# A change to a kernel

A Trainium2 kernel in raw Bass. Each change is traced through the code before it is run; then its result is given, and at the end why.

## The inputs

From the reference program:

~~~python
D_MODEL = 2048
BATCH = 1
SEQ = 256
DEPTH = 1
DEC_BATCH = 8
DEC_SEQ = 1
PAST_LEN = 2048
PAGE_SIZE = 128
D_MIX = D_MODEL
D_HGRN = D_MIX // 2
HGRN_DK = 128
HGRN_DV = 128
HGRN_HEADS = D_HGRN // HGRN_DV
D_FORGET = HGRN_HEADS * HGRN_DK
D_POOL = D_MIX - D_HGRN
POOL_WINDOWS = (2, 4, 8, 16)
N_POOL = len(POOL_WINDOWS)
D_PG = D_POOL // N_POOL
POOL_BUF = max(POOL_WINDOWS) - 1
D_IN = 2 * D_FORGET + 2 * D_HGRN + D_POOL
D_FF = -(-(8 * D_MODEL) // (3 * 256)) * 256
PLE_DIM = 256
CHUNK = 16
EPS = 1e-6
kernel_name = "hymba_hgrn2_multiscale_pool_decoder"
_drawn_inputs = setup_inputs
def setup_inputs(seed: int = 0) -> dict:
    key = jax.random.key(seed)
    ks = jax.random.split(key, 20)
    f32 = jnp.float32
    def nrm(k, shape, scale):
        return jax.random.normal(k, shape, f32) * scale
    def gain(k, shape):
        return 1.0 + 0.02 * jax.random.normal(k, shape, f32)
    return {
        'x_prompt': nrm(ks[0], (BATCH, SEQ, D_MODEL), 1.0),
        'x_sample': nrm(ks[1], (DEC_BATCH, DEC_SEQ, D_MODEL), 1.0),
        'state_hgrn': nrm(ks[2], (DEPTH, DEC_BATCH, HGRN_HEADS, HGRN_DK, HGRN_DV), 0.5),
        'state_pool': nrm(ks[3], (DEPTH, DEC_BATCH, POOL_BUF, D_POOL), 1.0),
        'p_prompt': nrm(ks[4], (DEPTH, BATCH, SEQ, PLE_DIM), 1.0),
        'p_sample': nrm(ks[5], (DEPTH, DEC_BATCH, DEC_SEQ, PLE_DIM), 1.0),
        'g_mix': gain(ks[6], (DEPTH, D_MODEL)),
        'w_in': nrm(ks[7], (DEPTH, D_MODEL, D_IN), D_MODEL ** -0.5),
        'lb_logits': nrm(ks[8], (DEPTH, D_FORGET), 0.5),
        'g_head': gain(ks[9], (DEPTH, HGRN_DV)),
        'w_pool': nrm(ks[10], (DEPTH, N_POOL, D_PG, D_PG), D_PG ** -0.5),
        'pool_scale': gain(ks[11], (DEPTH, D_POOL)),
        'w_out': nrm(ks[12], (DEPTH, D_MIX, D_MODEL), D_MIX ** -0.5),
        'g_ffn': gain(ks[13], (DEPTH, D_MODEL)),
        'w_gate_up': nrm(ks[14], (DEPTH, D_MODEL, 2 * D_FF), D_MODEL ** -0.5),
        'w_down': nrm(ks[15], (DEPTH, D_FF, D_MODEL), D_FF ** -0.5),
        'w_ple': nrm(ks[16], (DEPTH, PLE_DIM, D_MODEL), PLE_DIM ** -0.5),
        'g_ple': gain(ks[17], (DEPTH, D_MODEL)),
        'w_ple_gate': nrm(ks[18], (DEPTH, D_MODEL, D_MODEL), D_MODEL ** -0.5),
        'g_final': gain(ks[19], (D_MODEL,)),
    }
def setup_inputs(seed=0):
    import zlib
    import numpy as np
    out = dict(_drawn_inputs(seed))
    spreads = {}
    factors = {'g_head': 7.106, 'pool_scale': 5.444, 'g_ffn': 4.746, 'g_ple': 7.438, 'g_final': 2.91}
    for name, (base, spread) in spreads.items():
        noise = np.random.default_rng([zlib.crc32(name.encode()), seed]).standard_normal(out[name].shape)
        drawn = base * np.exp(spread * noise) if base else spread * noise
        out[name] = __import__('jax').numpy.asarray(drawn.astype(out[name].dtype))
    for name, factor in factors.items():
        out[name] = (out[name] * factor).astype(out[name].dtype)
    return out
~~~

## The kernel

This version passes the check below. Parts that the changes do not touch are left out, as marked.

~~~python
from contextlib import ExitStack
import numpy as np
import concourse.bass as bass
from concourse import mybir
ALU = mybir.AluOpType
ACT = mybir.ActivationFunctionType
F32 = mybir.dt.float32
F16 = mybir.dt.float16
U8 = mybir.dt.uint8
P = 128
D = 2048
KT = D // P
SEQ = 256
NSAMP = 8
TOK = SEQ + NSAMP
HEADS = 8
DK = 128
PAIRS = HEADS // 2
# ... lines 19 to 22 left out
DFF = 5632
# ... lines 24 to 26 left out
COLS = 512
BLOCK_KT = 2
TPG = COLS // P
RAW_SLOTS = 4
HL_SLOTS = 8
AHEAD = 4
WSCALE = 1024.0
NSCALE = 8.0
HSCALE = 0.25
C_N = 1.0 / (WSCALE * NSCALE)
C_FFN = C_N
# ... lines 38 to 42 left out
            ("pool_scale", 8), ("lb_logits", 8), ("g_head", 1))
VEC_AT = {}
for _name, _n in VEC_ROWS:
    VEC_AT[_name] = (sum(n for _, n in VEC_ROWS[:len(VEC_AT)]), _n)
# ... lines 47 to 53 stand in the diff
        self.b0 = prev.b_end if prev else 0
        self.v0 = prev.v_end if prev else 0
        self.t0 = prev.t_end if prev else 0
        self.a0 = prev.a_end if prev else 0
        self.l0 = list(prev.l_end) if prev else [0] * RAW_SLOTS
        self.b_end = self.b0 + groups * bpg
# ... lines 60 to 66 stand in the diff
        return i * self.bpg + (self.b0 + j)
    def raw_slot(self, j):
        return (self.v0 + j) % RAW_SLOTS
    def hl_slot(self, j):
        return (self.v0 + j) % HL_SLOTS
    def landed(self, i, j):
        s = self.raw_slot(j)
        own = sum(self.raw_slot(k) == s for k in range(j + 1))
        return i * (self.per[s] * self.dmas) + (self.l0[s] + own * self.dmas)
    def padded(self, i):
        return self.vstep != self.bpg or (self.after_pad and isinstance(i, int) and i == 0)
    def raw_before(self, i, j):
        return 2 if self.padded(i) and j < 2 else RAW_SLOTS
    def hl_before(self, i, j):
        return 6 if self.padded(i) and j < 6 else HL_SLOTS
    def tile(self, i, n, j=0):
        return (j * TPG if self.closed else i * TPG) + (self.t0 + n)
    def one_tile(self, i):
        return self.narrow and isinstance(i, int) and i == self.groups - 1
    def tile_done(self, i, n, j=0):
        if self.one_tile(i):
            return "used", self.block(i, 2 * n + 1) + 1
        if n == TPG - 1:
            return "used", self.block(i, j if self.closed else self.bpg - 1) + 1
        return "acc_done", (j if self.closed else i) * (TPG - 1) + (self.a0 + n + 1)
# ... lines 92 to 94 left out
for _ in range(OUT_GROUPS - 1):
    S_OUT_O.append(Stage(S_OUT_O[-1] if S_OUT_O else S_IN, 1, 4))
S_POOL = Stage(S_OUT_O[-1], 1, 2, closed=True)
S_OUT_O.append(Stage(S_POOL, 1, 4))
# ... lines 99 to 110 stand in the diff
IN_GATED = (0, 1, 3, 4, 6, 7)
IN_BLOCKS = S_IN.b_end
QUAD_AT = (17, 41)
# ... lines 114 to 117 left out
WINDOW_AT = (75, 77, 84, 85)
PD_HI_AT, PD_LO_AT = 86, 88
X_TURN_AT, X_LOAD_AT, PT_AT, CONST_AT = 42, 16, 16, 8
# ... lines 121 to 126 stand in the diff
X_SCALED = 4
MIX_BLOCKS = [(S_IN, b // 8, b % 8) for b in range(IN_BLOCKS)]
MIX_BLOCKS += [(st, 0, j) for st in S_OUT_O[:-1] for j in range(4)]
# ... lines 130 to 134 left out
JOBS = [("xs", "dve"), ("xq", "dve"), ("vec", "dve")]
# ... lines 136 to 143 left out
        elif _r in range(2, 16, 2):
            JOBS += [(f"lv_{_c}_{_r // 2 - 1}", "dve")]
        elif _r in (9, 11):
# ... lines 147 to 149 left out
        elif _r in (18, 19):
            JOBS += [(f"ks_{2 * _c + _r - 18}", "act")]
        elif _r in (20, 21):
# ... lines 153 to 159 left out
        elif _r in (2, 4):
# ... lines 161 to 178 left out
JOB = {name: n for n, (name, _) in enumerate(JOBS)}
JOB_BANKS = 4
# ... lines 181 to 185 left out
def drain_of(name):
    return JOBS[JOB[name]][1], drained_value(JOB[name])
def build(nc, io):
    with ExitStack() as ctx:
        def sb(name, shape, dt=F32):
            return ctx.enter_context(nc.sbuf_tensor(name, shape, dt))
# ... lines 192 to 199 stand in the diff
        big = sb("big", [P, 6 * HEADS * TOK])
        hid = sb("hid", [P, KT * TOK])
        n_hi = nrm[:, 0:KT * TOK // 2].bitcast(F16).rearrange("p (k t) -> p k t", t=TOK)
        n_lo = nrm[:, KT * TOK // 2:].bitcast(F16).rearrange("p (k t) -> p k t", t=TOK)
        m_hi = mix[:, 0:KT * TOK // 2].bitcast(F16).rearrange("p (k t) -> p k t", t=TOK)
# ... lines 205 to 218 left out
        FFW = FT * TOK // 2
        ff_hi = big[:, 0:FFW].bitcast(F16).rearrange("p (k t) -> p k t", t=TOK)
        ff_lo = big[:, FFW:2 * FFW].bitcast(F16).rearrange("p (k t) -> p k t", t=TOK)
        xn_tok = big[:, 0:2 * D].rearrange("p (a d) -> p a d", a=2)
        ple_tok = big[:, 3 * D:3 * D + 2 * PLE].rearrange("p (a d) -> p a d", a=2)
        ple_smp = big[0:NSAMP, 3 * D + 2 * PLE:3 * D + 3 * PLE]
# ... lines 225 to 231 stand in the diff
        pd_hi = big[:, 0:HEADS * TOK // 2].bitcast(F16).rearrange("p (k t) -> p k t", t=TOK)
        pd_lo = big[:, HEADS * TOK // 2:HEADS * TOK].bitcast(F16).rearrange("p (k t) -> p k t", t=TOK)
        scores = mix[:, 0:1536].rearrange("p (a h t) -> p a h t", a=3, h=4)
        k_end_tok = mix[:, 1536:2560].rearrange("p (h a d) -> p h a d", h=4, a=2)
        v_tok = mix[:, 2560:3584].rearrange("p (h a v) -> p h a v", h=4, a=2)
        kv_smp = xe[:, 0:512].bitcast(F16).rearrange("p (s h j d) -> p s h j d", s=2, h=2, j=2)
        buf_tok = xe[0:NSAMP * POOL_BUF, 1024:2048]
        WPAD = 16
        win = [xe[:, 2048 + 544 * n:2592 + 544 * n].rearrange("p (h t) -> p h t", h=2) for n in range(2)]
        u_last = xe[0:POOL_BUF + NSAMP, 3136:4160]
        kv_wide = [xe[:, n:n + 1024].bitcast(F16).rearrange("p (s c r) -> p s c r", s=2, r=32) for n in (3136, 1024)]
# ... lines 243 to 253 stand in the diff
        ident = sb("ident", [P, P])
        ones = sb("ones", [P, P])
        ident16 = sb("ident16", [P, P], F16)
# ... lines 257 to 281 left out
        sq_act, sq_dve = gate_t[:, 3, 0:2], gate_t[:, 3, 8:10]
        xs_sq = mix[:, 0:KT * NSAMP].rearrange("p (k b) -> p k b", b=NSAMP)
        xs_n = mix[:, KT * NSAMP:2 * KT * NSAMP].rearrange("p (k b) -> p k b", b=NSAMP)
        xs_ssq = mix[:, 2 * KT * NSAMP:2 * KT * NSAMP + NSAMP]
# ... lines 286 to 291 stand in the diff
        gate_ready = sem("gate_ready")
        job_done = sem("job_done")
        drained = {"act": sem("drained_act"), "dve": sem("drained_dve")}
        x_in = [sem("x_in0"), sem("x_in1"), sem("x_in_smp")]
        id_in, c_in, v_in, p_in, buf_in = sem("id_in"), sem("c_in"), sem("v_in"), sem("p_in"), sem("buf_in")
        state_in = [sem("state_in0"), sem("state_in1")]
        state_out = [sem("state_out0"), sem("state_out1")]
        stored, buf_stored = sem("stored"), sem("buf_stored")
        const_ready, idle_ready, xq_ready, ns_ready = sem("const_ready"), sem("idle_ready"), sem("xq_ready"), sem("ns_ready")
        xs_ready, ns_hi = sem("xs_ready"), sem("ns_hi")
        x_blk_in, masks_ready, x_ready = sem("x_blk_in"), sem("masks_ready"), sem("x_ready")
        sq_ready, mean_ready, rstd_ready, xn_ready = sem("sq_ready"), sem("mean_ready"), sem("rstd_ready"), sem("xn_ready")
        n_hi_ready, n_ready, n_odd = sem("n_hi_ready"), sem("n_ready"), sem("n_odd")
        q16_ready, s_hi_ready, s_lo_ready = sem("q16_ready"), sem("s_hi_ready"), sem("s_lo_ready")
        lev_ready, tot_ready, zero_ready = sem("lev_ready"), sem("tot_ready"), sem("zero_ready")
        sf_out = sem("sf_out")
        pool_ready, pd_hi_ready, pd_ready = sem("pool_ready"), sem("pd_hi_ready"), sem("pd_ready")
        mix_tmp, mix_hi, mix_ready = sem("mix_tmp"), sem("mix_hi"), sem("mix_ready")
        chain = sem("chain")
        esum_ready, hsq_ready, diag_ready = sem("esum_ready"), sem("hsq_ready"), sem("diag_ready")
        out_chain, ffn_chain, down_chain, gate_chain = (sem(n) for n in ("out_chain", "ffn_chain", "down_chain", "gate_chain"))
        e_rstd, e_ready, osq_ready, kv4_ready, xn_bc, rs_final = sem("e_rstd"), sem("e_ready"), sem("osq_ready"), sem("kv4_ready"), sem("xn_bc"), sem("rs_final")
# ... lines 314 to 319 stand in the diff
        def y_bank(eng, name):
            eng.wait_ge(job_done, job_value(name))
            return wrk[:, JOB[name] % JOB_BANKS, :]
        def y_cols(c):
            return slice(Y_GROUPS[c][0] * P, (Y_GROUPS[c][-1] + 1) * P)
        def wait_tile(eng, st, i, n, j=0):
            name, value = st.tile_done(i, n, j)
            eng.wait_ge(named[name], value)
# ... lines 328 to 330 left out
        w_gu = io["w_gate_up"].rearrange("o (k p) (s n) -> p (o k) s n", p=P, s=2)
        w_pool = io["w_pool"].rearrange("o g (k p) n -> p (o g) k n", p=P)
        block = ctx.enter_context(nc.Block())
        @block.sync
        def _(sp):
            def load(st, i, j, src, first=False):
                if not first:
                    sp.wait_ge(lo_done, st.block(i, j) - st.raw_before(i, j) + 1)
                s = st.raw_slot(j)
                dst = raw[:, s, :]
                if st.dmas == 2:
                    dst = dst.rearrange("p (k s n) -> p k s n", k=BLOCK_KT, s=2)
                    for half in range(2):
                        sp.dma_start(dst[:, :, half, :], src[:, :, half, :]).then_inc(landed[s], 16)
                    return
                if len(src.shape) == 3:
                    dst = dst.rearrange("p (k n) -> p k n", k=src.shape[1])
                elif len(src.shape) == 4:
                    dst = dst.rearrange("p (g k n) -> p g k n", g=src.shape[1], k=src.shape[2])
                sp.dma_start(dst, src).then_inc(landed[s], 16)
            def std(w):
                return lambda i, j: w[:, 2 * j:2 * j + 2, bass.ds(i * COLS, COLS)]
# ... lines 353 to 359 stand in the diff
                for j in range(8):
                    load(S_IN, i, j, std(w_in)(IN_COLS[i], j), first=i == 0 and j < RAW_SLOTS)
            for i, st in enumerate(S_OUT_O):
# ... lines 363 to 365 left out
                for j in range(4):
                    load(st, 0, j, std(w_out)(i, j))
            for i, st in enumerate(S_OUT_P):
                for j in range(4):
# ... lines 370 to 375 stand in the diff
            with sp.Fori(0, S_DOWN.groups) as i:
                for j in range(S_DOWN.bpg):
                    load(S_DOWN, i, j, std(w_down)(i, j))
# ... lines 379 to 397 left out
            sp.wait_ge(state_out[0], 16 * PAIRS)
            sp.wait_ge(state_out[1], 16 * PAIRS)
        @block.gpsimd
        def _(pool):
# ... lines 402 to 404 left out
            for name, n in VEC_ROWS:
                at = VEC_AT[name][0]
                src = io[name].rearrange("a (k p) -> (a k) p", p=P) if name != "g_final" else \
                    io[name].rearrange("(k p) -> k p", p=P)
                pool.dma_start(vec_rows[at:at + n, :], src).then_inc(v_in, 16)
# ... lines 410 to 457 left out
        def _(act):
            def split(st, i, j):
                act.wait_ge(landed[st.raw_slot(j)], 16 * st.landed(i, j))
                b = st.block(i, j)
                if not (isinstance(b, int) and b < HL_SLOTS):
                    act.wait_ge(used, b - st.hl_before(i, j) + 1)
                nc.scalar.activation(hi[:, st.hl_slot(j), :], raw[:, st.raw_slot(j), :], ACT.Copy,
                                     scale=WSCALE).then_inc(hi_done, 1)
            def gates(st, i, ns, c, j=0, reuse=False):
                for n in ns:
                    if reuse:
                        act.wait_ge(acc_free, st.tile(i, n) - (TPG - 1))
                    wait_tile(act, st, i, n, j)
                    if st is S_IN and IN_KIND[i] == "f":
                        head, tail, smp = pieces(gate_t[:, n, :])
                        nc.scalar.activation(head, acc[:, n, 0:P], ACT.Sigmoid, scale=c)
                        nc.scalar.activation(backwards(tail), acc[:, n, P:SEQ], ACT.Sigmoid, scale=c)
                        nc.scalar.activation(smp, acc[:, n, SEQ:TOK], ACT.Sigmoid, scale=c).then_inc(gate_ready, 1)
                        continue
                    nc.scalar.activation(gate_t[:, n, :], acc[:, n, 0:TOK], ACT.Sigmoid, scale=c).then_inc(gate_ready, 1)
            def group(st, i, evac, nxt=None, between=None, done=AHEAD, late=0):
                for j in range(done, st.bpg):
                    split(st, i, j)
                    if between and j == AHEAD + 1:
                        between()
                if nxt is None:
                    for j in range(AHEAD - late):
                        split(st, i + 1, j)
                else:
                    for j in range(min(AHEAD, nxt.bpg)):
                        split(nxt, 0, j)
                evac()
                for j in range(AHEAD - late, AHEAD):
                    split(st, i + 1, j)
# ... lines 492 to 515 left out
            for k in range(KT):
# ... lines 517 to 525 left out
                nc.scalar.activation(n_hi[:, k, 0:SEQ], wrk[:, JOB[f"n1_{k}"] % JOB_BANKS, 0:SEQ], ACT.Copy,
                                     scale=gm8[:, k:k + 1]).then_inc(n_hi_ready, 1)
            def evict_in(i):
# ... lines 529 to 533 left out
                dst = v_all if IN_KIND[i] == "v" else u_all
# ... lines 535 to 619 left out
            def square_h(i):
                for n in range(TPG):
                    act.wait_ge(acc_free, S_OUT_P[i].tile(0, n) + 1)
                    act.wait_ge(out_chain, i * TPG + (n + 1))
                    nc.scalar.activation(gate_t[:, n, :], h_all[:, i * TPG + n, :], ACT.Square).then_inc(hsq_ready, 1)
            for b in range(MIX_END):
# ... lines 626 to 644 left out
                if b == PD_HI_AT:
                    act.wait_ge(pool_ready, len(WINDOWS))
                    act.wait_ge(pd_ready, 1)
                    nc.scalar.activation(pd_hi, pd_all, ACT.Copy, scale=NSCALE).then_inc(pd_hi_ready, 1)
# ... lines 649 to 654 left out
                if b in O_MIX_AT:
                    mix_high(O_MIX_AT.index(b))
            square_h(OUT_GROUPS - 1)
            act.wait_ge(acc_free, S_PLE.t0)
# ... lines 659 to 665 stand in the diff
                        .then_inc(acc_free, 1)
                if j == 0:
                    act.wait_ge(mean_ready, 4)
# ... lines 669 to 681 stand in the diff
                group(S_DOWN, i, lambda: None)
            group(S_DOWN, S_DOWN.groups - 1, lambda: None, S_GATE)
            act.wait_ge(e_ready, KT)
            group(S_GATE, 0, lambda: gates(S_GATE, 0, range(TPG), C_H))
# ... lines 686 to 718 left out
        def _(dve):
            links = [0]
            stt, ts, tt = nc.vector.scalar_tensor_tensor, nc.vector.tensor_scalar, nc.vector.tensor_tensor
# ... lines 722 to 728 left out
            def split(st, i, j):
                dve.wait_ge(hi_done, st.block(i, j) + 1)
                stt(lo[:, st.hl_slot(j), :], raw[:, st.raw_slot(j), :], WSCALE, hi[:, st.hl_slot(j), :],
                    ALU.mult, ALU.subtract).then_inc(lo_done, 1)
            def group(st, i, evac, nxt=None, between=None, done=AHEAD, late=0):
                later = [(st, i, j) for j in range(done, st.bpg)]
                later += [(st, i + 1, j) for j in range(AHEAD - late)] if nxt is None else \
                    [(nxt, 0, j) for j in range(min(AHEAD, nxt.bpg))]
                for n, s in enumerate(later):
                    split(*s)
                    if between:
                        between(n)
                evac()
                for j in range(AHEAD - late, AHEAD):
                    split(st, i + 1, j)
# ... lines 744 to 791 left out
            def v(name):
                at, n = VEC_AT[name]
# ... lines 794 to 823 left out
            def constants():
# ... lines 825 to 828 left out
                for l in range(LEVELS - 2):
                    for a in range(2):
                        at, n = P + 2 * (P - (P >> l)) + a * (64 >> l), 64 >> l
# ... lines 832 to 851 left out
            def evict_in(i):
                if i not in IN_GATED:
                    return
                gate0, at = IN_GATED.index(i) * TPG, TPG * IN_HALF[i]
# ... lines 856 to 871 left out
            def level(c, l):
# ... lines 873 to 882 left out
                for x, first in ((q, 1), (k, 0)):
                    for a in range(2):
                        at, own, other = slice(a * n, (a + 1) * n), first ^ a, 1 - (first ^ a)
# ... lines 886 to 925 left out
            def take_scores(c, l):
# ... lines 927 to 935 left out
                for a in range(2):
                    at = P + 2 * (P - (P >> l)) + a * n
# ... lines 938 to 970 left out
            def window(g):
# ... lines 972 to 975 left out
                dst = win[0]
# ... lines 977 to 979 left out
                while m < w:
                    last, dst = dst, win[n % 2]
# ... lines 982 to 1030 left out
            for b in range(MIX_END):
# ... lines 1032 to 1062 left out
                    drain(nc.vector.tensor_copy(sb_sum[:].rearrange("p k b -> p (k b)"), bank("sb")[:, 0:64]), "sb")
# ... lines 1064 to 1074 left out
                if b == SAMPLE_AT[-1] + 10:
                    dve.wait_ge(drained["dve"], drain_of(f"os_{PAIRS - 1}")[1])
                    tt(o_sq[:], o_smp[:], o_smp[:], ALU.mult).then_inc(osq_ready, 1)
# ... lines 1078 to 1081 left out
                if b == PD_LO_AT:
                    dve.wait_ge(pd_hi_ready, 1)
                    stt(pd_lo, pd_all, NSCALE, pd_hi, ALU.mult, ALU.subtract).then_inc(pd_ready, 1)
# ... lines 1085 to 1093 left out
                if b == OSS_AT:
                    wait_job("oss")
                    link(drain(ts(o_ms[:], bank("oss")[:, 0:64].rearrange("p (h b) -> p h b", b=NSAMP), 1.0 / P,
# ... lines 1097 to 1102 left out
                    ks = slice(2 * (b - X_TURN_AT), 2 * (b - X_TURN_AT) + 2)
                    dve.wait_ge(x_blk_in, 16 * 4 * (SEQ // 32))
                    nc.vector.transpose(h_all[:, ks, 0:SEQ], x_blk[:, ks, :]).then_inc(x_ready, 1)
                if b == POOL_AT + 2:
# ... lines 1107 to 1127 stand in the diff
                    n_part.then_inc(xn_ready, 1)
                    if k == KT - 1:
                        dve.wait_ge(xn_ready, X_SCALED + KT)
                        drain(nc.vector.memset(e_ssq, 0.0), "hb")
# ... lines 1132 to 1150 stand in the diff
                dve.wait_ge(esum_ready, i * 2 + 1)
                tt(e_ssq, e_ssq, e_sq, ALU.add).then_inc(esum_ready, 1)
# ... lines 1153 to 1165 stand in the diff
            nc.vector.memset(h_ssq, 0.0)
            def evac_down(i):
                for n in range(TPG):
                    wait_tile(dve, S_DOWN, i, n)
                    h = tile_of(h_all, i, n)
                    stt(h, acc[:, n, 0:TOK], C_FF, h, ALU.mult, ALU.add).then_inc(acc_free, 1)
                for n in range(TPG):
                    h, nh = tile_of(h_all, i, n), tile_of(n_hi, i, n)
                    dve.wait_ge(acc_free, S_DOWN.tile(i, n) + 1)
                    ts(nh, h, HSCALE, None, ALU.mult).then_inc(down_chain, 1)
                    dve.wait_ge(down_chain, i * TPG + (n + 1))
                    stt(tile_of(n_lo, i, n), h, HSCALE, nh, ALU.mult, ALU.subtract).then_inc(n_ready, 1)
            def scale_e(i, n):
                e = tile_of(e_all, i, n)
                tt(e, e, rstd_bc, ALU.mult).then_inc(e_ready, 1)
# ... lines 1181 to 1183 left out
            group(S_DOWN, last_down, lambda: evac_down(last_down), S_GATE,
                  between=lambda n: scale_e(last_down, n - 4) if 4 <= n < 8 else None)
            def gate_tile(i, n, summed=True):
                dve.wait_ge(gate_ready, i * TPG + (SIG_GATE + n + 1))
                h = tile_of(h_all, i, n)
                stt(tg32[:, 0, :], gate_t[:, n, :], one(g_ple, i, n), tile_of(e_all, i, n),
                    ALU.mult, ALU.mult).then_inc(acc_free, 1)
                dve.wait_ge(acc_free, S_GATE.tile(i, n) + 1)
                tt(h, h, tg32[:, 0, :], ALU.add).then_inc(gate_chain, 1)
                dve.wait_ge(gate_chain, (i * TPG + n) * 3 + 1)
                tt(h_sq, h, h, ALU.mult).then_inc(gate_chain, 1)
                if summed:
                    dve.wait_ge(gate_chain, (i * TPG + n) * 3 + 2)
                    tt(h_ssq, h_ssq, h_sq, ALU.add).then_inc(gate_chain, 1)
# ... lines 1198 to 1200 left out
            at, n = VEC_AT["g_ple"]
# ... lines 1202 to 1250 left out
        def _(pe):
            mm = nc.tensor.matmul
# ... lines 1253 to 1265 left out
            def stream(st, i, x_hi, x_lo, ready=None, layout=None, sigmoid_frees=False, woven=None):
                for j in range(st.bpg):
                    pe.wait_ge(lo_done, st.block(i, j) + 1)
                    if ready:
                        ready(j)
                    small = woven(j) if woven else iter(())
                    narrow = st.one_tile(i)
                    if st is S_IN and j == 0 and i == 0:
                        first_block(small)
                        continue
                    for n in (j // 2,) if narrow else range(TPG):
                        if j == 0 or st.closed or (narrow and j % 2 == 0):
                            t = st.tile(i, n, j)
                            if st is S_IN and IN_KIND[i - 1] == "f":
                                pe.wait_ge(gate_ready, TPG * IN_GATED.index(i - 1) + n + 1)
                            elif sigmoid_frees:
                                pe.wait_ge(gate_ready, t - (S_GATE.t0 - SIG_GATE) - (TPG - 1))
                            elif not (isinstance(t, int) and t < TPG):
                                pe.wait_ge(acc_free, t - (TPG - 1))
                        out = acc[:, n, 0:TOK]
                        for kk in range(8 if narrow else BLOCK_KT):
                            at, kt = layout(j, n, kk) if layout else (kk * COLS + n * P, BLOCK_KT * j + kk)
                            if narrow:
                                at, kt = kk * P, 8 * (j % 2) + kk
                            wh = hi[:, st.hl_slot(j), at:at + P]
                            wl = lo[:, st.hl_slot(j), at:at + P]
                            first = kk == 0 and (j == 0 or st.closed)
                            final = kk == BLOCK_KT - 1 and (j == st.bpg - 1 or st.closed)
                            if narrow:
                                first, final = kk == 0 and j % 2 == 0, kk == 7 and j % 2 == 1
                            mm(out, wh, x_hi[:, kt, :], start=first, stop=False)
                            next(small, None)
                            mm(out, wh, x_lo[:, kt, :], start=False, stop=False)
                            next(small, None)
                            last = mm(out, wl, x_hi[:, kt, :], start=False, stop=final)
                            if narrow:
                                if kk == 7:
                                    last.then_inc(used, 1)
                            elif kk == BLOCK_KT - 1:
                                if n == TPG - 1:
                                    last.then_inc(used, 1)
                                elif final:
                                    last.then_inc(acc_done, 1)
                            next(small, None)
                    for _ in small:
                        pass
# ... lines 1312 to 1373 left out
            def sample_kv(p):
                pe.wait_ge(kv4_ready, p // 2 + 1)
                out = job(f"kv_{p}").bitcast(F16)
                for n in range(8):
                    at = 16 * (p % 2) + 4 * (n % 4)
# ... lines 1379 to 1413 left out
            def level_scores(c, l):
# ... lines 1415 to 1418 left out
                for h in range(4):
                    q = q_all[:, 4 * c + h, 0:SEQ]
                    right = bass.AP(q.tensor, q.offset + size, [list(q.ap[0]), [P - size, 2], [2 * size, P >> (l + 1)], [1, size]])
# ... lines 1422 to 1552 left out
            def out_ready(j):
# ... lines 1554 to 1556 left out
                if j == 2:
                    pe.wait_ge(drained["dve"], drain_of(f"ot_{PAIRS - 1}")[1])
# ... lines 1559 to 1565 left out
            pe.wait_ge(acc_free, S_POOL.t_end)
# ... lines 1567 to 1575 left out
            def sum_h(j):
                if j == 1:
                    token_sums("hs", out_chain, TPG + KT)
                if j == 2:
                    out = job("hb")
                    pe.wait_ge(diag_ready, 1)
                    mm(out[:, 0:SEQ], ones[:], diag, start=True, stop=True)
                    mm(out[:, SEQ:TOK], ones[0:NSAMP, :], diag_smp, start=True, stop=True).then_inc(job_done, 1)
            stream(S_PLE, 0, pt_hi, pt_lo, ready=sum_h, layout=lambda j, n, kk: (kk * COLS + n * P, kk))
# ... lines 1585 to 1592 stand in the diff
            with pe.Fori(0, S_DOWN.groups) as i:
                stream(S_DOWN, i, ff_hi, ff_lo, ready=lambda j: pe.wait_ge(ff_ready, j + 1))
            def y_transposes(c):
# ... lines 1596 to 1609 left out
            stream(S_GATE, 0, n_hi, n_lo, ready=lambda j: pe.wait_ge(n_ready, KT // 2 + 2 * j + 2))
# ... lines 1611 to 1614 left out
            def square_sums(name, src, done):
                out = job(name)
                pe.wait_ge(gate_chain, done)
# ... lines 1618 to 1628 left out
            late = [job(f"yp_3_{a}") for a in range(2)]
# ... lines 1630 to 1642 left out
def _constants():
    s, t = np.arange(P)[:, None], np.arange(P)[None, :]
    masks = [s == t]
    for l in range(LEVELS - 1):
        right = t[:, (t[0] >> l) % 2 == 1]
# ... lines 1648 to 1658 left out
def kernel(**inputs):
# ... lines 1660 to 1664 left out
    for name, a in given.items():
        arrays[f"in_{name}_dram"] = a
        io[name] = nc.dram_tensor(f"in_{name}_dram", a.shape, mybir.dt.from_np(a.dtype), kind="ExternalInput").ap()
    for name, shape in _OUTS:
        io[name] = nc.dram_tensor(f"out_{name}_dram", shape, F32, kind="ExternalOutput").ap()
# ... lines 1670 to 1672 left out
~~~

## The check

Each version is built for the chip and then run in the instruction-level simulator with its race detector on. The run must end, and the outputs must be finite and agree with the reference within bounds. A version can fail by a data race, a semaphore race, a deadlock, NaN or inf, wrong values, a read of memory that it has not written, or a refusal by the build. The simulator fills memory that was never written with NaN and refuses most reads of bytes that still belong to an earlier tile.

## Change 1, to the kernel above

~~~diff
--- before.py
+++ after.py
@@ -47,7 +47,7 @@
 NVEC = sum(n for _, n in VEC_ROWS)
 class Stage:
     def __init__(self, prev, groups, bpg, closed=False, vstep=None, after_pad=False, dmas=1,
-                 narrow=False):
+                 narrow=False, by_block=False):
         self.dmas, self.narrow = dmas, narrow
         self.groups, self.bpg, self.closed, self.after_pad = groups, bpg, closed, after_pad
         self.vstep = vstep or bpg
@@ -60,7 +60,7 @@
         self.v_end = self.v0 + groups * self.vstep
         closings = groups * (bpg if closed else 1)
         self.t_end = self.t0 + TPG * closings
-        self.a_end = self.a0 + (TPG - 1) * (closings - narrow)
+        self.a_end = self.a0 + (0 if by_block else (TPG - 1) * (closings - narrow))
         self.per = [sum((self.v0 + j) % RAW_SLOTS == s for j in range(bpg)) for s in range(RAW_SLOTS)]
         self.l_end = [self.l0[s] + groups * self.per[s] * dmas for s in range(RAW_SLOTS)]
     def block(self, i, j):
@@ -99,12 +99,13 @@
 for _ in range(OUT_GROUPS):
     S_OUT_P.append(Stage(S_OUT_P[-1] if S_OUT_P else S_OUT_O[-1], 1, 4))
 S_PLE = Stage(S_OUT_P[-1], 1, 4, closed=True)
-S_FFN = Stage(S_PLE, DFF // 256, 8, dmas=2)
+S_FFN0 = Stage(S_PLE, 1, 8, dmas=2)
+S_FFN = Stage(S_FFN0, DFF // 256 - 1, 8, by_block=True)
 S_DOWN = Stage(S_FFN, 4, FT // BLOCK_KT, vstep=24)
 S_GATE = Stage(S_DOWN, 4, 8, after_pad=True, narrow=True)
 NBLOCKS = S_GATE.b_end
 SIG_FFN = 6 * TPG
-SIG_GATE = SIG_FFN + 2 * S_FFN.groups
+SIG_GATE = SIG_FFN + 2 * (DFF // 256)
 IN_COLS = (0, 2, 4, 1, 3, 5, 6, 7, 8, 9)
 IN_KIND = ("q", "f", "v", "q", "f", "v", "g", "g", "u", "u")
 IN_HALF = (0, 0, 0, 1, 1, 1, 0, 1, 0, 1)
@@ -121,6 +122,9 @@
 X_FIRST = 27
 VEC_K, EXP_K = 8, 10
 FFN_SPLITS = (6, 9, 12)
+HALF_T = TOK // 2
+FAST_PAIRS = (0, 1)
+NPAIRS = len(FAST_PAIRS)
 IDLE_MMS = (37, 9, 2, 10, 6, 3)
 HALF_D = D // 2
 EARLY_SPLITS = (2, 4, 6, 8, 10, 12, 14)
@@ -192,8 +196,8 @@
         def sem(name):
             return ctx.enter_context(nc.semaphore(name))
         raw = sb("raw", [P, RAW_SLOTS, BLOCK_KT * COLS])
-        hi = sb("hi", [P, HL_SLOTS, BLOCK_KT * COLS], F16)
-        lo = sb("lo", [P, HL_SLOTS, BLOCK_KT * COLS], F16)
+        hl = sb("hl", [P, 2, HL_SLOTS * BLOCK_KT * COLS], F16)
+        hi, lo = (hl[:, n, :].rearrange("p (s c) -> p s c", s=HL_SLOTS) for n in range(2))
         nrm = sb("nrm", [P, KT * TOK])
         mix = sb("mix", [P, KT * TOK])
         xe = sb("xe", [P, 3 * D])
@@ -225,7 +229,10 @@
         vec_rows = big[0:NVEC, 3 * D + 3 * PLE:3 * D + 3 * PLE + P]
         junk = big[:, 4 * D:5 * D]
         masks_f = big[:, 5 * D:5 * D + MASKS]
-        e_sq, e_ssq = mix[:, 0:TOK], mix[:, TOK:2 * TOK]
+        spare = xe[:, KT * TOK:]
+        e_sq, e_ssq = spare[:, 0:TOK], spare[:, TOK:2 * TOK]
+        comb = spare[:, 2 * TOK:4 * TOK]
+        u2 = spare[:, 4 * TOK:4 * TOK + HALF_T]
         x_blk = big[:, 4 * HEADS * TOK:4 * HEADS * TOK + KT * SEQ].rearrange("p (k t) -> p k t", t=SEQ)
         y_tok = big[:, 0:2 * D].rearrange("p (a d) -> p a d", a=2)
         y_smp = big[0:NSAMP, 2 * D:3 * D]
@@ -243,11 +250,14 @@
         sb_sum = sb("sb_sum", [P, 8, NSAMP])
         state = sb("state", [P, 2, NSAMP, P])
         s16 = sb("s16", [P, 2, NSAMP, P], F16)
+        t16 = mix[:, :].bitcast(F16).rearrange("p (h f q t) -> p h f q t", h=2, f=4, t=HALF_T)
         s_hi = (s16[:, 0], xe[:, 512:1024].bitcast(F16).rearrange("p (b v) -> p b v", b=NSAMP))
         s_lo = (s16[:, 1], mix[:, 3584:4096].bitcast(F16).rearrange("p (b v) -> p b v", b=NSAMP))
         q16 = sb("q16", [P, HEADS, NSAMP, 2], F16)
         s_final = sb("s_final", [P, 4, P])
         o_tok = sb("o_tok", [P, HEADS, 2, P])
+        s_sum = [x.bitcast(F16).rearrange("p (f h q c) -> p f h q c", f=4, h=2, c=P)
+                 for x in (state[:].rearrange("p h b v -> p (h b v)"), o_tok[:].rearrange("p h a v -> p (h a v)"))]
         gate_t = sb("gate_t", [P, TPG, TOK])
         a32 = sb("a32", [P, 2, TOK])
         tg32 = sb("tg32", [P, 2, TOK])
@@ -286,6 +296,11 @@
         idle16 = hi[:, HL_SLOTS - 1, 0:TOK]
         acc = ctx.enter_context(nc.psum_tensor("acc", [P, TPG, 512], F32))
         wrk = ctx.enter_context(nc.psum_tensor("wrk", [P, JOB_BANKS, 512], F32))
+        acc_a, acc_b = acc[:, 2, :], acc[:, 3, :]
+        acc_c = wrk[:, (JOB["es"] + 2) % JOB_BANKS, :]
+        p1, p5, p7 = (acc_c[:, n * HALF_T:(n + 1) * HALF_T] for n in range(3))
+        p2, p3, p6 = (acc_a[:, n * HALF_T:(n + 1) * HALF_T] for n in range(3))
+        p4 = acc_b[:, 0:HALF_T]
         landed = [sem(f"landed{s}") for s in range(RAW_SLOTS)]
         hi_done, lo_done, used = sem("hi_done"), sem("lo_done"), sem("used")
         acc_done, acc_free = sem("acc_done"), sem("acc_free")
@@ -314,6 +329,8 @@
         y_scaled_dve, y_scaled_act = sem("y_scaled_dve"), sem("y_scaled_act")
         rs0_ready, xn_act, packed = sem("rs0_ready"), sem("xn_act"), sem("packed")
         ff_ready, hg_ready, xn_o = sem("ff_ready"), sem("hg_ready"), sem("xn_o")
+        t_ready, sum_ready, p1_ready, up_chain, ff_hi_ready = (
+            sem(n) for n in ("t_ready", "sum_ready", "p1_ready", "up_chain", "ff_hi_ready"))
         named = {"used": used, "acc_done": acc_done}
         def ntmp(k):
             return (a32, tg32)[k % 4 // 2][:, k % 2, :]
@@ -353,7 +370,7 @@
             def one_tile(w):
                 return lambda i, j: w[:, 8 * (j % 2):8 * (j % 2) + 8, (i * TPG + j // 2) * P:(i * TPG + j // 2 + 1) * P]
             def gate_up(i, j):
-                return w_gu[:, 2 * j:2 * j + 2, :, bass.ds(i * 256, 256)]
+                return w_gu[:, 4 * (j % 4):4 * (j % 4) + 4, j // 4, bass.ds(i * 256 + 256, 256)]
             sp.dma_start(x_tok[:, 0, :], io["x_prompt"][0, 0:P, :]).then_inc(x_in[0], 16)
             sp.dma_start(x_tok[:, 1, :], io["x_prompt"][0, P:SEQ, :]).then_inc(x_in[1], 16)
             for i in range(S_IN.groups):
@@ -370,6 +387,8 @@
                     load(st, 0, j, std(w_out)(i, 4 + j))
             for j in range(4):
                 load(S_PLE, 0, j, w_ple[:, :, j * COLS:(j + 1) * COLS])
+            for j in range(8):
+                load(S_FFN0, 0, j, w_gu[:, 2 * j:2 * j + 2, :, 0:256])
             with sp.Fori(0, S_FFN.groups) as i:
                 for j in range(8):
                     load(S_FFN, i, j, gate_up(i, j))
@@ -659,7 +678,7 @@
             act.wait_ge(buf_stored, 16 * 3)
             for j in range(4):
                 if j < 3:
-                    split(S_FFN, 0, j)
+                    split(S_FFN0, 0, j)
                 for n in range(TPG):
                     wait_tile(act, S_PLE, 0, n, j)
                     nc.scalar.activation(e_all[:, TPG * j + n, :], acc[:, n, 0:TOK], ACT.Copy, scale=C_N)\
@@ -669,13 +688,34 @@
                     nc.scalar.activation(rs[:], rs[:], ACT.Sqrt).then_inc(rstd_ready, 1)
                 for k in ((), range(0, 2), range(2, 6), range(6, KT))[j]:
                     if k in FFN_SPLITS:
-                        split(S_FFN, 0, 3 + FFN_SPLITS.index(k))
+                        split(S_FFN0, 0, 3 + FFN_SPLITS.index(k))
                     act.wait_ge(xn_ready, X_SCALED + k + 1)
                     nc.scalar.activation(n_hi[:, k, :], ntmp(k), ACT.Copy).then_inc(n_hi_ready, 1)
-            group(S_FFN, 0, lambda: gates(S_FFN, 0, range(2), C_FFN), done=3 + len(FFN_SPLITS), late=1)
-            with act.Fori(1, S_FFN.groups - 1) as i:
-                group(S_FFN, i, lambda: gates(S_FFN, i, range(2), C_FFN))
-            group(S_FFN, S_FFN.groups - 1, lambda: gates(S_FFN, S_FFN.groups - 1, range(2), C_FFN), S_DOWN)
+            for j in (6, 7):
+                split(S_FFN0, 0, j)
+            for j in range(AHEAD - 1):
+                split(S_FFN, 0, j)
+            gates(S_FFN0, 0, range(2), C_FFN)
+            split(S_FFN, 0, AHEAD - 1)
+            def ff_high(i):
+                act.wait_ge(ffn_chain, i + 1)
+                nc.scalar.activation(ff_hi[:, bass.ds(i * 2, 2), :], a32[:], ACT.Copy).then_inc(ff_hi_ready, 1)
+            def ffn_group(i, nxt, i_nxt):
+                split(S_FFN, i, 4)
+                ff_high(i)
+                for j in range(5, 8):
+                    split(S_FFN, i, j)
+                act.wait_ge(used, S_FFN.block(i, 3) + 1)
+                for n in range(2):
+                    nc.scalar.activation(gate_t[:, n, :], acc[:, n, 0:TOK], ACT.Sigmoid, scale=C_FFN).then_inc(gate_ready, 1)
+                for j in range(AHEAD):
+                    split(nxt, i_nxt, j)
+                act.wait_ge(used, S_FFN.block(i, 7) + 1)
+                nc.scalar.activation(comb[:, 0:HALF_T], p1, ACT.Copy).then_inc(p1_ready, 1)
+            with act.Fori(0, S_FFN.groups - 1) as i:
+                ffn_group(i, S_FFN, i + 1)
+            ffn_group(S_FFN.groups - 1, S_DOWN, 0)
+            ff_high(S_FFN.groups)
             act.wait_ge(mean_ready, 5)
             nc.scalar.activation(rstd_bc, rstd_bc, ACT.Sqrt).then_inc(rstd_ready, 1)
             with act.Fori(0, S_DOWN.groups - 1) as i:
@@ -1107,21 +1147,21 @@
                     nc.vector.memset(h_ssq, 0.0).then_inc(out_chain, TPG)
             out_tiles(S_OUT_P[-1], OUT_GROUPS - 1)
             out_sums(OUT_GROUPS - 1)
-            split(S_FFN, 0, 0)
+            split(S_FFN0, 0, 0)
             wait_job("hs")
             token_rstd("hs", 5).then_inc(xn_bc, 1)
             dve.wait_ge(xn_bc, 1)
             for a in range(2):
                 ts(diag[:, a * P:(a + 1) * P], ident[:], rs[:, a:a + 1], None, ALU.mult)
             ts(diag_smp, ident[0:NSAMP, 0:NSAMP], rs[0:NSAMP, 2:3], None, ALU.mult).then_inc(diag_ready, 1)
-            split(S_FFN, 0, 1)
+            split(S_FFN0, 0, 1)
             wait_job("hb")
             for k in range(KT + 2):
                 if k < KT:
                     if k == 4:
-                        split(S_FFN, 0, 2)
+                        split(S_FFN0, 0, 2)
                     elif k - 2 in FFN_SPLITS:
-                        split(S_FFN, 0, 3 + FFN_SPLITS.index(k - 2))
+                        split(S_FFN0, 0, 3 + FFN_SPLITS.index(k - 2))
                     if k >= 4:
                         dve.wait_ge(n_odd if k % 2 else n_ready, k // 2 - 1)
                     n_part = stt(ntmp(k), h_all[:, k, :], gf8[:, k:k + 1], bank("hb")[:, 0:TOK], ALU.mult, ALU.mult)
@@ -1132,19 +1172,63 @@
                 if k >= 2 and k % 2 == 0:
                     dve.wait_ge(n_hi_ready, KT + k - 1)
                     tt(n_lo[:, k - 2, :], ntmp(k - 2), n_hi[:, k - 2, :], ALU.subtract).then_inc(n_ready, 1)
-            def evac_ffn(i):
+            def gate_ffn(st, i, g):
                 for n in range(2):
-                    dve.wait_ge(gate_ready, i * 2 + (SIG_FFN + n + 1))
+                    dve.wait_ge(gate_ready, g * 2 + (SIG_FFN + n + 1))
                     stt(tg32[:, n, :], acc[:, n, 0:TOK], C_FFN, gate_t[:, n, :], ALU.mult, ALU.mult).then_inc(acc_free, 1)
-                dve.wait_ge(acc_free, S_FFN.tile(i, 2))
+            def evac_ffn0():
+                gate_ffn(S_FFN0, 0, 0)
+                dve.wait_ge(acc_free, S_FFN0.tile(0, 2))
                 for n in range(2):
-                    wait_tile(dve, S_FFN, i, 2 + n)
-                    stt(a32[:, n, :], acc[:, 2 + n, 0:TOK], C_FFN, tg32[:, n, :], ALU.mult, ALU.mult).then_inc(acc_free, 1)
+                    wait_tile(dve, S_FFN0, 0, 2 + n)
+                    last = stt(a32[:, n, :], acc[:, 2 + n, 0:TOK], C_FFN, tg32[:, n, :], ALU.mult, ALU.mult)
+                    last.then_inc(acc_free, 1)
+                dve.wait_ge(acc_free, S_FFN0.tile(0, 4))
+                dve.sem_inc(ffn_chain, 1)
+            def up_ffn(i):
+                dve.wait_ge(p1_ready, i + 1)
+                tt(u2, p6, comb[:, 0:HALF_T], ALU.add).then_inc(up_chain, 1)
+                dve.wait_ge(up_chain, i * 3 + 1)
+                tt(comb[:, HALF_T:3 * HALF_T].rearrange("p (a t) -> p a t", a=2),
+                   acc_c[:, HALF_T:3 * HALF_T].rearrange("p (a t) -> p a t", a=2),
+                   u2.unsqueeze(1).to_broadcast([P, 2, HALF_T]), ALU.add).then_inc(up_chain, 1)
+                dve.wait_ge(up_chain, i * 3 + 2)
+                tt(comb[:, 3 * HALF_T:], p5, comb[:, 2 * HALF_T:3 * HALF_T], ALU.add).then_inc(up_chain, 1)
+                dve.wait_ge(ff_ready, i + 1)
+                tt(a32[:, 0, :], acc_a[:, 0:TOK], comb[:, 0:TOK], ALU.add).then_inc(acc_free, 1)
+                dve.wait_ge(up_chain, i * 3 + 3)
+                tt(a32[:, 1, :], acc_b[:, 0:TOK], comb[:, TOK:], ALU.add).then_inc(acc_free, 1)
                 dve.wait_ge(acc_free, S_FFN.tile(i, 4))
-                fh = ff_hi[:, bass.ds(i * 2, 2), :]
-                ts(fh, a32[:], 1.0, None, ALU.mult).then_inc(ffn_chain, 1)
-                dve.wait_ge(ffn_chain, i + 1)
-                tt(ff_lo[:, bass.ds(i * 2, 2), :], a32[:], fh, ALU.subtract).then_inc(ff_ready, 1)
+                stt(a32[:], a32[:], C_FFN, tg32[:], ALU.mult, ALU.mult).then_inc(ffn_chain, 1)
+            def ff_low(i):
+                dve.wait_ge(ff_hi_ready, i + 1)
+                at = bass.ds(i * 2, 2)
+                tt(ff_lo[:, at, :], a32[:], ff_hi[:, at, :], ALU.subtract).then_inc(ff_ready, 1)
+            def token_sums_ffn(f):
+                for h, n in enumerate((n_hi, n_lo)):
+                    r = n.rearrange("p (q k) t -> p q k t", k=2)
+                    r11, r12 = r[:, :, 0, 0:HALF_T], r[:, :, 0, HALF_T:]
+                    r21, r22 = r[:, :, 1, 0:HALF_T], r[:, :, 1, HALF_T:]
+                    t1, t3, t2, t4 = (t16[:, h, k] for k in range(4))
+                    dst, x, y, op = ((t1, r12, r11, ALU.subtract), (t3, r12, r22, ALU.add), (t2, t1, r22, ALU.add),
+                                     (t4, r21, t2, ALU.subtract))[f]
+                    if f >= 2:
+                        dve.wait_ge(t_ready, 2 * (2 * f - 4) + h + 1 - (f - 2))
+                    tt(dst, x, y, op).then_inc(t_ready, 1)
+            def weight_sums(i, u, f):
+                s0 = S_FFN.hl_slot(4 + 2 * u) * BLOCK_KT * COLS
+                w = hl[:, :, s0:s0 + 2 * BLOCK_KT * COLS].rearrange("p h (q k m c) -> p h q k m c", k=2, m=2, c=P)
+                s = s_sum[u]
+                n = i * (3 * NPAIRS) + 3 * FAST_PAIRS.index(u)
+                if f == 0:
+                    dve.wait_ge(lo_done, S_FFN.block(i, 5 + 2 * u) + 1)
+                    for k, x in enumerate((w[:, :, :, 1, 1], w[:, :, :, 0, 0])):
+                        last = tt(s[:, k], w[:, :, :, 0, 1], x, ALU.subtract)
+                    last.then_inc(sum_ready, 1)
+                    return
+                dve.wait_ge(sum_ready, n + f)
+                x = w[:, :, :, 0, 0] if f == 1 else w[:, :, :, 1, 0]
+                tt(s[:, f + 1], x, s[:, 0 if f == 1 else 2], ALU.subtract).then_inc(sum_ready, 1)
             def square_e(i):
                 e = tile_of(e_all, i, 0) if isinstance(i, int) else e_all[:, bass.ds(i, 1)].rearrange("p a t -> p (a t)")
                 tt(e_sq, e, e, ALU.mult).then_inc(esum_ready, 1)
@@ -1153,13 +1237,48 @@
                 dve.wait_ge(esum_ready, i * 2 + 2)
             dve.wait_ge(buf_stored, 16 * 3)
             dve.wait_ge(acc_free, S_PLE.t_end)
-            group(S_FFN, 0, lambda: evac_ffn(0), between=lambda n: square_e(0) if n == 2 else None, done=3 + len(FFN_SPLITS), late=1)
-            with dve.Fori(1, KT) as i:
-                group(S_FFN, i, lambda: evac_ffn(i), between=lambda n: square_e(i) if n == 2 else None)
-            with dve.Fori(KT, S_FFN.groups - 1) as i:
-                group(S_FFN, i, lambda: evac_ffn(i))
-            group(S_FFN, S_FFN.groups - 1, lambda: evac_ffn(S_FFN.groups - 1), S_DOWN)
-            dve.wait_ge(ff_ready, S_FFN.groups)
+            for j in (6, 7):
+                split(S_FFN0, 0, j)
+            split(S_FFN, 0, 0)
+            square_e(0)
+            for f in range(2):
+                token_sums_ffn(f)
+            split(S_FFN, 0, 1)
+            for f in range(2, 4):
+                token_sums_ffn(f)
+            split(S_FFN, 0, 2)
+            evac_ffn0()
+            split(S_FFN, 0, AHEAD - 1)
+            for n in range(2):
+                dve.wait_ge(state_out[n], 16 * PAIRS)
+            def ffn_group(i, nxt, i_nxt, between=None):
+                def sums(u, f):
+                    if u in FAST_PAIRS:
+                        weight_sums(i, u, f)
+                split(S_FFN, i, 4)
+                ff_low(i)
+                split(S_FFN, i, 5)
+                split(S_FFN, i, 6)
+                sums(0, 0)
+                sums(0, 1)
+                split(S_FFN, i, 7)
+                sums(0, 2)
+                sums(1, 0)
+                sums(1, 1)
+                gate_ffn(S_FFN, i, i + 1)
+                sums(1, 2)
+                for j in range(AHEAD):
+                    split(nxt, i_nxt, j)
+                    if between and j == 1:
+                        between()
+                up_ffn(i)
+            with dve.Fori(0, KT - 1) as i:
+                ffn_group(i, S_FFN, i + 1, lambda: square_e(i + 1))
+            with dve.Fori(KT - 1, S_FFN.groups - 1) as i:
+                ffn_group(i, S_FFN, i + 1)
+            ffn_group(S_FFN.groups - 1, S_DOWN, 0)
+            ff_low(S_FFN.groups)
+            dve.wait_ge(ff_ready, DFF // 256)
             wait_job("es")
             rstd_row("es", 6).then_inc(e_rstd, 1)
             dve.wait_ge(e_rstd, 1)
@@ -1585,8 +1704,51 @@
             def ffn_ready(j):
                 pe.wait_ge(n_ready, j + 1)
                 pe.wait_ge(n_odd, j + 1)
+            stream(S_FFN0, 0, n_hi, n_lo, ready=ffn_ready)
+            def ffn_block(i, j):
+                pe.wait_ge(lo_done, S_FFN.block(i, j) + 1)
+                slot, up, jj = S_FFN.hl_slot(j), j // 4, j % 4
+                fast = up and j // 2 - 2 in FAST_PAIRS
+                for m in range(2):
+                    if jj == 0 and not up:
+                        pe.wait_ge(acc_free, S_FFN.tile(i, m) - (TPG - 1))
+                    elif jj == 0 and m == 0:
+                        pe.wait_ge(acc_free, S_FFN.tile(i, 0))
+                    out = acc[:, 2 * up + m, 0:TOK]
+                    for kk in range(4):
+                        at, kt = kk * 256 + m * P, 4 * jj + kk
+                        wh, wl = hi[:, slot, at:at + P], lo[:, slot, at:at + P]
+                        mm(out, wh, n_hi[:, kt, :], start=jj == 0 and kk == 0, stop=False, skip_group_check=bool(up))
+                        if not fast:
+                            mm(out, wh, n_lo[:, kt, :], start=False, stop=False, skip_group_check=bool(up))
+                            last = mm(out, wl, n_hi[:, kt, :], start=False, stop=jj == 3 and kk == 3,
+                                      skip_group_check=bool(up))
+                if fast:
+                    u = j // 2 - 2
+                    begin, end = j == 4 + 2 * FAST_PAIRS[0], jj == 3
+                    n = i * (3 * NPAIRS) + 3 * FAST_PAIRS.index(u)
+                    def w(m, k):
+                        return lambda h, a: hl[:, h, slot * BLOCK_KT * COLS + (2 * a + k) * 256 + m * P:][:, 0:P]
+                    def s(f):
+                        return lambda h, a: s_sum[u][:, f, h, 2 * (j % 2) + a, :]
+                    def r(k, c):
+                        return lambda h, a: (n_hi, n_lo)[h][:, 4 * jj + 2 * a + k, c * HALF_T:(c + 1) * HALF_T]
+                    def t(f):
+                        return lambda h, a: t16[:, h, f, 2 * jj + a, :]
+                    for out, left, right, ready in ((p2, w(0, 1), r(1, 0), 0), (p4, w(1, 1), t(3), 0), (p1, w(0, 0), r(0, 0), 0),
+                                                    (p5, s(0), t(0), 1), (p7, s(1), t(1), 1), (p6, s(2), t(2), 2),
+                                                    (p3, s(3), r(1, 1), 3)):
+                        if ready:
+                            pe.wait_ge(sum_ready, n + ready)
+                        for a in range(2):
+                            mm(out, left(0, a), right(1, a), start=begin and a == 0 and out is p1, stop=False,
+                               skip_group_check=True)
+                            last = mm(out, left(1, a), right(0, a), start=False, stop=end and a == 1, skip_group_check=True)
+                last.then_inc(used, 1)
+            pe.wait_ge(t_ready, 8)
             with pe.Fori(0, S_FFN.groups) as i:
-                stream(S_FFN, i, n_hi, n_lo, ready=ffn_ready)
+                for j in range(8):
+                    ffn_block(i, j)
             out = job("es")
             pe.wait_ge(esum_ready, 2 * KT)
             mm(out[:, 0:TOK], ones[:], e_ssq, start=True, stop=True).then_inc(job_done, 1)
~~~

### Trace

1. The hunks, in order:
 - `Stage` gains `by_block`, which freezes `a_end`, the `acc_done` base.
 - The FFN splits into `S_FFN0` (1 group, dmas=2) and `S_FFN` (21 groups). `SIG_GATE` keeps 22 groups.
 - Constants `HALF_T` = 132, `FAST_PAIRS`, `NPAIRS` = 2.
 - `hi`/`lo` become views of one `hl`.
 - `e_sq`, `e_ssq` move into `spare`, the tail of `xe`; `comb`, `u2` are new there. `t16` covers `mix`; `s_sum` covers `state` and `o_tok`.
 - p1..p7 are placed in acc banks 2, 3 and one `wrk` bank.
 - New semaphores `t_ready`, `sum_ready`, `p1_ready`, `up_chain`, `ff_hi_ready`.
 - SP: `gate_up` loads four k rows of one half; separate loads for `S_FFN0`.
 - ACT: `ff_high`, `ffn_group`, copy of p1.
 - DVE: `evac_ffn0`, `up_ffn`, `ff_low`, `token_sums_ffn`, `weight_sums`, new loops.
 - PE: `ffn_block` with seven products for the hi/lo cross terms.

2. Counters. `S_FFN0` closes 4 tiles and 3 `acc_done`; `stream` gives exactly these. `ffn_block` raises only `used`, once per block, so `a_end = a0` fits. Blocks: 8 + 168 = 176 = 22*8 as before. `gate_ready`: gate_ffn waits `g*2 + SIG_FFN + n + 1`, g = 0..21, which matches 44 increments.

3. Slots. The stages give v0 of `S_FFN` as 80+12+2+4+16+4+8 = 126, so hl_slot(j) = (6+j)%8. Blocks 4,5 use slots 2,3 and blocks 6,7 use 4,5, so `s0 : s0+2048` does not wrap. Columns are kk*256+m*128 with kk=2a+k, which matches `(q k m c)`. Last load: i=20 covers columns 5376 to 5632, inside D_FF.

4. Does the algebra hold? With A(m,k) and B(k,c): s0=A21-A22, s1=A21-A11, s2=A11-s0, s3=A12-s2; t1=B12-B11, t3=B12+B22, t2=t1+B22, t4=B21-t2. u2=p1+p6.
 - C12 = u2+p5+p3: A11B12 + A11B22 - s0B22 + (A12-A11+s0)B22 = A11B12+A12B22.
 - C21 = u2+p7+p4 = A21B11 + A22(t1+B22) + A22(B21-t2) = A21B11+A22B21.
 - C22 = u2+p7+p5 = A21B11+A22(t1+B22)+(A21-A22)t1 = A21B12+A22B22.
 C11 = p1+p2. All right. hi*hi stays direct; rounding the sums to fp16 touches only cross terms that already carry a lo factor.

5. PSUM bits. The hi*hi matmul with start at j=4 clears banks 2 and 3. p2, p3, p4 then add, and p6 at columns 264..395 overwrites on its first write. p1's only start is at j=4, a=0, before p5 and p7 touch acc_c. The Trainium skill's PSUM page says a first matmul clears the whole bank's bits, not its data, so this order is right. Every DVE instruction in `up_ffn` has at most one PSUM operand.

6. Bank release. Trip i=0: PE gate tiles wait acc_free at t0-3 and t0-2, the two gate reads of `S_FFN0`; up waits t0. Middle trip i=10: t0+37, t0+38, then t0+40, reached only after both a32 adds of trip 9, which follow all reads of acc_c in DVE's queue. i=20 is alike. Closed by `pe.wait_ge(acc_free, S_FFN.tile(i, 0))`. The wrk bank's earlier tenant depends on the job list, which is left out.

7. Could ACT overwrite a hi slot while `weight_sums` reads it? ACT split(i+1,4) waits used(i,4), and PE finishes block 4 only after `sum_ready` n+3, the last sum of pair 0. Pair 1 is alike through used(i,6). `s_sum` is rewritten after `p1_ready`, which follows used(i,7). Inside `weight_sums`, f=1 waits n+1 for s0 and f=2 waits n+2 for s2: exact.

8. a32 and the chain. `evac_ffn0` raises ffn_chain to 1; up_ffn(i) raises it to i+2; ff_high(21) needs 22, met. up_ffn(i) waits ff_ready i+1 before rewriting a32, so ACT and DVE have both read it. `up_chain` waits i*3+1, +2, +3 each match the write that is read. A cycle? ACT's waits on used(i,3) come before its next splits, and DVE's gate_ffn needs only those sigmoids. No cycle.

9. `token_sums_ffn` increments, counted by hand. f=0: t1[h0] gives 1, t1[h1] gives 2. f=1: t3 gives 3 and 4. f=2: t2[h0] gives 5, t2[h1] gives 6. f=3: t4 gives 7 and 8. The wait is `2 * (2 * f - 4) + h + 1 - (f - 2)`.
 - f=2: 0+h+1 = 1, 2. t2 reads t1, finished at 1, 2. Exact.
 - f=3: 4+h+1-1 = 4, 5. t4 reads t2, finished at 5, 6. Each wait is one too low.
 So `t4 = r21 - t2` for h=0 may start with t_ready at 4, before t2[h0] has reported; for h=1 at 5, before t2[h1] has reported.

10. Does another line order them? The calls for f=2 and f=3 are consecutive in `for f in range(2, 4)`, with no split or other wait between. Between t2[h0] and t4[h0] stands only t2[h1]; between t2[h1] and t4[h1] only t4[h0]. Both its own waits name smaller values. The Trainium skill's VectorE page says the pipeline DRAIN does not make a same-engine read-after-write safe; it also reports that one intervening DVE op removed the stale read on silicon, so real values might be right. That measurement is not an ordering. The kernel itself waits in such cases with three instructions between: `evac_down` waits acc_free for each h after four writes. The suspicion stands: a write and a read of `t16[:, h, 2]` with no semaphore between.

11. Remaining places. `mix` is overwritten after `acc_free >= S_PLE.t_end`, and `state` after both `state_out` waits. PE reads t16 after `t_ready` 8, which is right. `spare` needs 1188 of 1920 words; who else used that tail stands in left-out lines.

12. Weighing: algebra, counters, banks and slots close. The short wait in f=3 is on every schedule, since no path adds the missing increment to the wait. It is met early, before the first `S_FFN` up block. The race detector is expected to report the read of t2 by the t4 subtraction; values may well be right, so a data race is the forecast.

Verdict before the run: it fails with a data race (chance of passing: 5 in 100).

### Result

The version failed with a data race.

~~~text
RaceCondition: Single-core race (core 0)
READ(nrm) without proper synchronization with prior op WRITE(nrm) which is Pool instruction #80, but this READ is only synchronized with Pool instructions through #79.
Prior Instruction I-832 :  PL TensorTensor wait:S[xn_ready]>=18 out=[dt.float16@nrm_set+7656:[[8448, 128], [1, 264]]] in=[dt.float32@a32_set+264:[[528, 128], [1, 264]], dt.float16@nrm_set+3432:[[8448, 128], [1, 264]]] op=AluOpType.subtract  update:S[n_odd]++1
Current Instruction I-3354 : DVE TensorTensor out=[dt.float16@mix_set+5280:[[8448, 128], [1, 1056]]] in=[dt.float16@nrm_set+4356:[[8448, 128], [528, 8], [1, 132]], dt.float16@nrm_set+4620:[[8448, 128], [528, 8], [1, 132]]] op=AluOpType.add  update:S[t_ready]++1
~~~

## Trying a fix

The DVE line forms `t3` for `h` = 1: 4356 is 4224 + 132, 4620 is 4224 + 264 + 132, so it reads the right halves of even and odd rows of `n_lo`. The Pool line writes `n_lo` row 13: 7656 = 4224 + 13 * 264. DVE's last wait on `n_odd`, at `k` = 15, is for `k // 2 - 1` = 6, covering rows 1 to 11. Rows 13 and 15 are Pool's seventh and eighth odd rows. The added `token_sums_ffn` reads them without a further wait; formerly only PE read them, after `n_odd` 8. A wait for `KT // 2` before the first sums supplies both. Even rows, DVE's own, are covered by `square_e(0)`'s `esum_ready` wait. Separately, step 9's short wait for `t4` needs 5 and 6, so `- (f - 2)` must go.

~~~diff
--- before.py
+++ after.py
@@ -1214,5 +1214,5 @@
                                      (t4, r21, t2, ALU.subtract))[f]
                     if f >= 2:
-                        dve.wait_ge(t_ready, 2 * (2 * f - 4) + h + 1 - (f - 2))
+                        dve.wait_ge(t_ready, 2 * (2 * f - 4) + h + 1)
                     tt(dst, x, y, op).then_inc(t_ready, 1)
             def weight_sums(i, u, f):
@@ -1242,4 +1242,5 @@
             split(S_FFN, 0, 0)
             square_e(0)
+            dve.wait_ge(n_odd, KT // 2)
             for f in range(2):
                 token_sums_ffn(f)
~~~

`n_odd` reaches 8, as PE's `ffn_ready(7)` already demands, and Pool's odd rows need nothing that DVE does later, so the new wait should end without a deadlock. It orders Pool's rows 13 and 15 before `t3`. The corrected `t_ready` waits are 1, 2, 5 and 6, each raised earlier in DVE's queue. The remaining risk is a hidden fault in a later hunk, such as an earlier tenant of `spare` or of the `acc_c` bank in left-out lines. Chance of passing: 86 in 100.

The patched version passed the check.

The run confirms the ordering wait on `n_odd` and the sufficiency of `square_e(0)`'s waits for the even rows, for the checker; the patched version was not run on a chip. The patch cures the fault and keeps the change. The wait stands earlier than it must: `t1` reads only even rows, yet now waits for Pool's odd ones. The try's "after `n_odd` 8" holds for row 15 alone: PE first read row 13 at `j` = 6, after `n_odd` 7. The `t_ready` hunk was not tested alone, and that Pool needs nothing later from DVE rested on left-out lines.

## Why change 1 failed

The deciding rule comes from the Trainium skill's overview: engines run in parallel and only semaphores order them. Before the change, PE's FFN stream held each read of an odd row of `n_lo` behind `pe.wait_ge(n_odd, j + 1)`; the new DVE reader took over no such wait. A chip could read stale words too, since no printed wait makes Pool finish first.

The trace in hindsight. The forecast was right, but by a wrong cause: the trace blamed `t_ready`, while the message reports Pool's write against DVE's read. No step asked who writes the odd tiles that `token_sums_ffn` reads. Step 12 is false in "The race detector is expected to report the read of t2 by the t4 subtraction": it reported the earlier `t3`, h=1.

Steps 9 and 10 found a real second gap in the waits at f=3. The patched version closes it with waits of 5 and 6; whether the checker would object to it alone was not run. The algebra, slot and counter steps recount correctly. Step 6 left the wrk bank's earlier tenant open on omitted lines, step 11 the users of `spare`; the patched version's pass clears both for the checker.

To carry over. When a change makes a new engine read a buffer whose tiles are written by several engines, list each writer's completion semaphore and compare the reader's last wait on each with the count that the tiles it reads need, or find another wait that orders those writes, as `esum_ready` does for the even rows here. A wait left from an earlier pipelined loop may stop short of the last tiles, here at 6 of 8.
